# A change to a kernel

A Trainium2 kernel in raw Bass. Each change is traced through the code before it is run; then its result is given, and at the end why.

## The inputs

From the reference program:

~~~python
D_MODEL = 1024
BATCH = 1
SEQ = 256
DEPTH = 2
GRID_W = 64
CTX_LEN = 256
N_MIXERS = 2
N_GDN_LAYERS = (DEPTH + 1) // 2
N_SWA_LAYERS = DEPTH // 2
GDN_HEADS = 8
GDN_DK = D_MODEL // GDN_HEADS
GDN_DV = GDN_DK
GDN_WIDTH = GDN_HEADS * GDN_DK
GDN_CONV = 5
GDN_CHUNK = 64
GDN_IN_WIDTH = 4 * GDN_WIDTH + 4 * GDN_HEADS
SWA_Q_HEADS = 16
SWA_KV_HEADS = 4
SWA_GROUP = SWA_Q_HEADS // SWA_KV_HEADS
SWA_HEAD_DIM = D_MODEL // SWA_Q_HEADS
SWA_Q_WIDTH = SWA_Q_HEADS * SWA_HEAD_DIM
SWA_KV_WIDTH = SWA_KV_HEADS * SWA_HEAD_DIM
WINDOW = 128
ATTN_BLOCK = 128
ROPE_BASE = 10000.0
ROPE_AXIS_DIM = SWA_HEAD_DIM // 2
PEER_HEADS = 8
N_KEYS = 128
N_EXPERTS = N_KEYS * N_KEYS
PEER_TOPK = 16
PEER_D_KEY = 256
PEER_HALF = PEER_D_KEY // 2
PEER_BLOCK = 128
ADA_CHUNKS = 6
RMS_EPS = 1e-6
NEG_INF = -1e30
F32 = jnp.float32
DEPTH_2 = 1
N_MEM = 256
HEAD_DIM = 64
MIX_WIDTH = D_MODEL
POOL_WIDTH = MIX_WIDTH // 4
POOL_WINDOWS = (2, 4, 8, 16)
POOL_GROUP = POOL_WIDTH // len(POOL_WINDOWS)
def setup_inputs(seed=0):
    out = dict(first_inputs(seed))
    for name, value in second_inputs(seed + 1).items():
        if name != "x":
            out[name + "_2"] = value
    return out
def setup_inputs(seed=0):
    import zlib
    import numpy as np
    out = dict(_drawn_inputs(seed))
    spreads = {}
    factors = {'norm1_g': 3.365,
     'gdn_norm_g': 4.044,
     'swa_sinks': 64.0,
     'mlstm_norm_g_2': 3.826,
     'q_norm_g_2': 8.0,
     'k_norm_g_2': 7.686,
     'norm_mem_g_2': 8.0,
     'pool_scale_2': 2.747,
     'norm_ffn_g_2': 3.501}
    for name, (base, spread) in spreads.items():
        noise = np.random.default_rng([zlib.crc32(name.encode()), seed]).standard_normal(out[name].shape)
        drawn = base * np.exp(spread * noise) if base else spread * noise
        out[name] = jnp.asarray(drawn.astype(out[name].dtype))
    for name, factor in factors.items():
        out[name] = (out[name] * factor).astype(out[name].dtype)
    return out
~~~

## The kernel

This version passes the check below. Parts that the changes do not touch are left out, as marked.

~~~python
from contextlib import ExitStack
import numpy as np
import concourse.bass as bass
from concourse import mybir
F32 = mybir.dt.float32
F32R = mybir.dt.float32r
U32 = mybir.dt.uint32
ACT = mybir.ActivationFunctionType
ALU = mybir.AluOpType
AX = mybir.AxisListType
P = 128
D = 1024
DC = D // P
# ... lines 14 to 16 left out
BANK = 512
# ... lines 18 to 34 left out
    def at(self, n):
        return self.base + n
    def done(self, n):
        self.base += n
class Chain:
    def __init__(self, eng, sig):
        self.eng, self.sig, self.n = eng, sig, 0
# ... lines 42 to 47 left out
def constant_arrays():
# ... lines 49 to 51 left out
    out = {
        "ident": np.eye(P),
# ... lines 54 to 93 left out
    out.update(cos_a=cos_a, sin_a=sin_a, swap_a=swap_a, cos_b=cos_b, sin_b=sin_b, swap_b=swap_b)
# ... lines 95 to 107 left out
        self.at, self.n = {}, 0
# ... lines 109 to 121 left out
LATE = ("cos_a", "sin_a", "swap_a", "cos_b", "sin_b", "swap_b", "window", "pool_rc")
DELTA = ("cum_f", "cum_b", "strict_f", "strict_b", "chunk_lo", "chunk_hi") + tuple(
    f"lev{t}{lv}" for lv in range(LEVELS) for t in ("", "T"))
CONSTS = Pack([(k, v.shape[1]) for k, v in constant_arrays().items() if k not in LATE + DELTA])
DELTAS = Pack([(k, v.shape[1]) for k, v in constant_arrays().items() if k in DELTA])
LATER = Pack([(k, v.shape[1]) for k, v in constant_arrays().items() if k in LATE])
class Core:
# ... lines 129 to 133 left out
    def sig(self, name):
        if name not in self.sigs:
            self.sigs[name] = Signal(self.nc, name)
        return self.sigs[name]
# ... lines 138 to 140 left out
    def banks(self, ctx, n, name="ps"):
        self.count += 1
        return ctx.enter_context(self.nc.psum_tensor(f"{name}_{self.count}", [P, n, BANK], F32))
def load(k, pairs):
    s = k.sig("stage_loaded")
    with k.nc.Block() as block:
        @block.sync
        def _(sp):
            for dst, src in pairs:
                sp.dma_start(dst, src).then_inc(s.h, DMA_DONE)
            sp.wait_ge(s.h, s.at(DMA_DONE * len(pairs)))
    s.done(DMA_DONE * len(pairs))
class Arrival:
    def __init__(self, k, pairs):
        self.loaded = k.sig("arrived")
        self.n = DMA_DONE * len(pairs)
        with k.nc.Block() as block:
            @block.sync
            def _(sp):
                for dst, src in pairs:
                    sp.dma_start(dst, src).then_inc(self.loaded.h, DMA_DONE)
# ... lines 162 to 167 left out
class Stream:
    def __init__(self, k, ctx, w, kc, bufs=2):
# ... lines 170 to 175 left out
        self.wb = k.sb(ctx, self.name + "_stream", [bufs, kc, min(BANK, self.n)])
        with k.nc.Block() as block:
            @block.sync
            def _(sp):
                for g in range(min(bufs, -(-self.n // BANK))):
                    self.fetch(sp, g, g)
    def width(self, g):
        return min(self.n - g * BANK, BANK)
    def fetch(self, sp, g, u):
        cols = self.width(g) if isinstance(g, int) else BANK
        sp.dma_start(self.wb[:, u, :, 0:cols], self.src[:, :, bass.ds(g * BANK, cols)]).then_inc(
            self.loaded[u].h, DMA_DONE)
def linear_T(k, hT, kc, T, n, evac, stream, engine="scalar", after=None, beside=None):
    nc = k.nc
    made, psum_free = k.sig("lin_made"), k.sig("lin_psum_free")
    groups = -(-n // BANK)
    whole = n // BANK
    pairs = whole // 2
    per = BANK // P
# ... lines 195 to 280 left out
def norm_T(k, xT, kc, T, out, one, mults, adds=None):
# ... lines 282 to 323 left out
class AdaParams:
    GROUPS = 6 * D // BANK
    TURN = 4
    TURNS = GROUPS // TURN
    def __init__(self, k, ctx, layer, ada_w, params, consts, mod):
        nc = k.nc
        self.layer, self.params, self.mod = layer, params, mod
        self.stacked = CONSTS(consts, "stacked")
        self.src = ada_w.rearrange("(c p) n -> p c n", p=P)
        self.slot = [k.sig(f"ada_slot{n}") for n in range(self.TURN)]
        self.used, self.part_ready, self.turned = (k.sig("ada_" + x) for x in ("used", "part", "turned"))
        self.cs = k.sb(ctx, "c_silu", [DC, 32])
        self.ring = k.sb(ctx, "ada_ring", [self.TURN, DC, BANK])
        self.part = k.sb(ctx, "ada_part", [2, BANK])
# ... lines 338 to 351 left out
    def fetch(self, sp, g):
        sp.dma_start(self.ring[:, g % self.TURN], self.src[:, :, g * BANK:(g + 1) * BANK]).then_inc(self.slot[g % self.TURN].h, DMA_DONE)
# ... lines 354 to 357 left out
    def tensor(self, pe, turn):
        for n in range(self.TURN):
# ... lines 360 to 371 left out
            m.then_inc(self.turned.h, 1)
    def scalar(self, act, turn):
        for g in range(turn * self.TURN, (turn + 1) * self.TURN):
            act.wait_ge(self.used.h, self.used.at(g + 1))
            if g >= 2:
                act.wait_ge(self.turned.h, self.turned.at(g - 1))
            act.activation(self.part[:, g % 2], self.pb[:, g % 2, :], ACT.Copy).then_inc(self.part_ready.h, 1)
    def finish(self, k):
# ... lines 380 to 387 left out
        for s in (self.used, self.part_ready, self.turned):
# ... lines 389 to 437 left out
def normalise_heads(k, vT, heads, T, consts, mean, mult):
    nc = k.nc
    sq, summed, chain, root, spread, used = (k.sig(x) for x in ("nh_sq", "nh_sum", "dve_chain", "nh_root", "nh_spread", "nh_used"))
    row = CONSTS(consts, "one_col")
    rows = slice(0, 16)
    with ExitStack() as ctx:
# ... lines 444 to 447 left out
        with nc.Block() as block:
# ... lines 449 to 457 left out
            def _(pe):
# ... lines 459 to 462 left out
                for h in range(heads):
                    if h >= 4:
                        pe.wait_ge(used.h, used.at(h - 3))
                    sel = CONSTS(consts, "ident")[rows, h:h + 1].broadcast_to([16, P])
# ... lines 467 to 482 left out
def transpose_many(k, jobs, ident):
    nc = k.nc
    turned, even, odd = k.sig("turned"), k.sig("turn_taken_even"), k.sig("turn_taken_odd")
    n = len(jobs)
    with ExitStack() as ctx:
        ps = k.banks(ctx, 4)
        with nc.Block() as block:
            @block.tensor
            def _(pe):
                for i, (_, ins) in enumerate(jobs):
# ... lines 493 to 495 left out
                    for a, x in enumerate(ins):
                        m = pe.transpose(ps[0:x.shape[1], i % 4, a * P:a * P + x.shape[0]], x, ident[0:x.shape[0], 0:x.shape[0]])
                    m.then_inc(turned.h, 1)
# ... lines 499 to 503 left out
            def _(act):
                for i in range(0, n, 2):
                    act.wait_ge(turned.h, turned.at(i + 1))
                    act.activation(jobs[i][0], bank(i), ACT.Copy).then_inc(even.h, 1)
            @block.vector
            def _(dve):
                for i in range(1, n, 2):
                    dve.wait_ge(turned.h, turned.at(i + 1))
                    dve.tensor_copy(jobs[i][0], bank(i)).then_inc(odd.h, 1)
    turned.done(n)
    even.done((n + 1) // 2)
    odd.done(n // 2)
def gdn_gates(k, ab, params, consts, deltas, g, beta, gc, e_rest, beta_eg, chunk_e):
# ... lines 517 to 520 left out
    with ExitStack() as ctx:
# ... lines 522 to 551 left out
        with nc.Block() as block:
            @block.tensor
            def _(pe):
                for t in range(4):
# ... lines 556 to 558 left out
                    pe.matmul(ps[:, 1, 16 * t:16 * t + 16], CONSTS(consts, "pair64"), g[:, t, :], start=True, stop=True)
# ... lines 560 to 579 left out
def gdn_tiles(k, visit, tiles, qT, kT, k_tok, v_tok, consts, deltas, g, beta, gc, e_rest, beta_eg, chunk_e, state, oT, u):
    nc = k.nc
    C = lambda name: DELTAS(deltas, name) if name in DELTAS.at else CONSTS(consts, name)
# ... lines 583 to 594 left out
    with ExitStack() as ctx:
# ... lines 596 to 598 left out
        L = k.sb(ctx, "L", [4, 4, P])
# ... lines 600 to 681 left out
        with ExitStack() as c2:
# ... lines 683 to 686 left out
            with nc.Block() as block:
                @block.tensor
                def _(pe):
                    for lv in range(LEVELS):
                        for q in range(4):
# ... lines 692 to 696 left out
                            for a in range(4):
                                rhs = XT[:, q, a] if lv else C("ident")
# ... lines 699 to 713 left out
                def _(dve):
                    for lv in range(LEVELS):
                        for q in range(4):
# ... lines 717 to 719 left out
                            if lv == 0:
                                dve.tensor_tensor(X[:, q], L[:, q], lev(q, 0, False), ALU.mult).then_inc(k.sig("inv_first").h, 1)
                                dve.wait_ge(k.sig("inv_first").h, k.sig("inv_first").at(q + 1))
                                dve.tensor_tensor(X[:, q], heads4(C("ident")), X[:, q], ALU.subtract).then_inc(x_done.h, 1)
                                dve.wait_ge(z_taken.h, z_taken.at(n + 1))
                                dve.tensor_tensor(XT[:, q], heads4(C("ident")), Z[:, q], ALU.subtract).then_inc(x_done.h, 1)
# ... lines 726 to 739 left out
        vb, kb, kd = dec, decT, L
        wT = k.sb(ctx, "w_T", [4, 4, P])
        uw, v_scaled = k.sig("gd_uw"), k.sig("gd_scaled")
        with ExitStack() as c2:
            ps = k.banks(c2, 8)
            with nc.Block() as block:
                @block.tensor
                def _(pe):
                    for q in range(4):
                        pe.wait_ge(v_scaled.h, v_scaled.at(q + 1))
                        for a in range(4):
                            pe.matmul(ps[:, 2 * q, a * P:a * P + P], XT[:, q, a], vb[:, q, a], start=True, stop=True)
# ... lines 752 to 765 left out
                def _(dve):
                    for q in range(4):
                        hs, _ts = span(q)
                        t = batches[q][1]
                        dve.tensor_tensor(vb[:, q], v_tok[:, t, hs, :], col4(beta, q), ALU.mult)
# ... lines 771 to 779 left out
        with ExitStack() as c2:
# ... lines 781 to 784 left out
            def place(s, q):
                d, t, hg = batches[q]
                half = s if d == 0 else 1 - s
                return d, t, hg, half, slice(64 * half, 64 * half + 64), slice(8 * d + 4 * hg, 8 * d + 4 * hg + 4)
            with nc.Block() as block:
                @block.tensor
                def _(pe):
                    def from_state(n):
                        s, q = units[n]
                        d, t, hg, half, hp, st = place(s, q)
# ... lines 795 to 802 left out
                    for n, (s, q) in enumerate(units):
                        d, t, hg, half, hp, st = place(s, q)
# ... lines 805 to 818 left out
                def _(dve):
                    for n, (s, q) in enumerate(units):
                        d, t, hg, half, hp, st = place(s, q)
# ... lines 822 to 824 left out
                        for a in range(4):
                            cd = chunk_e[:, 2 * t + half, st.start + a:st.start + a + 1]
                            dve.scalar_tensor_tensor(out=state[:, st.start + a, :], in0=state[:, st.start + a, :], scalar=cd,
                                                     in1=stb[:, n % 2, a * P:a * P + P], op0=ALU.mult, op1=ALU.add).then_inc(s_done.h, 1)
                        tok = slice(t * P + 64 * half, t * P + 64 * half + 64)
# ... lines 830 to 841 left out
def gdn_layer(k, hT, xT, params, consts, deltas, mod, W):
    nc = k.nc
    C = lambda name: CONSTS(consts, name)
    with ExitStack() as outer:
        oT = k.sb(outer, "gdn_oT", [8, TALL])
        with ExitStack() as ctx:
# ... lines 848 to 862 left out
            transpose_many(k, jobs, C("ident"))
# ... lines 864 to 866 left out
            transpose_many(k, jobs, C("ident"))
# ... lines 868 to 891 left out
def rms_heads(k, vT, heads, T, one, gain, width=P):
    nc = k.nc
    sq, summed, plus, root, inv = (k.sig(x) for x in ("l2_sq", "l2_sum", "l2_plus", "l2_root", "l2_inv"))
    with ExitStack() as ctx:
        x2 = k.sb(ctx, "rh_x2", [heads, T])
        ps = k.banks(ctx, 8)
        with nc.Block() as block:
# ... lines 899 to 911 left out
            def _(dve):
# ... lines 913 to 915 left out
                for h in range(heads):
# ... lines 917 to 919 left out
                    dve.scalar_tensor_tensor(out=vT[:, h, :], in0=vT[:, h, :], scalar=gain, in1=x2[:, h],
# ... lines 921 to 923 left out
def residual_linear(k, hT, kc, T, xT, stream, mod=None, part=None, x0=0):
    spans = [(0, 0, CTX), (1, CTX, TALL)] if T == TALL else [(1, 0, T)]
    def evac(eng, psum, ch):
        for vec, a, b in spans:
            dst = xT[:, bass.ds(ch, 1), x0 + a:x0 + b].rearrange("p a t -> p (a t)")
            if mod is None:
                m = eng.tensor_tensor(dst, psum[:, a:b], dst, ALU.add)
            else:
                scalar = mod[:, bass.ds(ch + part * DC, 1), vec]
                m = eng.scalar_tensor_tensor(out=dst, in0=psum[:, a:b], scalar=scalar, in1=dst, op0=ALU.mult, op1=ALU.add)
        return m
    linear_T(k, hT, kc, T, D, evac, engine="vector", stream=stream)
def modulated(k, layer, xT, T, out, one, params, mod, gain, part, x0=0):
    nc = k.nc
    with ExitStack() as ctx:
        mult = k.sb(ctx, "mod_mult", [2, DC])
        a0 = PARAMS.at[gain][0] + layer * DC
# ... lines 941 to 955 left out
def peer_select(k, qT, sub, T, consts, selT, ada=None):
    nc = k.nc
    C = lambda name: CONSTS(consts, name)
# ... lines 959 to 961 left out
        k.sig(x) for x in ("pk_scored", "pk_drained", "pk_top", "dve_chain", "pk_shift", "pk_exp", "pk_ready"))
    turned, freed = k.sig("pk_turned"), k.sig("pk_banks_free")
    with ExitStack() as ctx:
# ... lines 965 to 978 left out
        with nc.Block() as block:
            def turn(pe, t):
# ... lines 981 to 983 left out
                for x in range(3):
                    m = pe.transpose(pt[:, 0, x * P:x * P + P], sel[:, x, :], C("ident"))
                m.then_inc(turned.h, 1)
# ... lines 987 to 1006 left out
            def _(act):
# ... lines 1008 to 1014 left out
                for t in range(tiles):
# ... lines 1016 to 1021 left out
                    act.wait_ge(turned.h, turned.at(t + 1))
                    act.activation(selT[:, :, t * P:t * P + P], pt[:, 0, 0:3 * P].rearrange("p (x n) -> p x n", x=3), ACT.Copy).then_inc(freed.h, 1)
            @block.vector
            def _(dve):
# ... lines 1026 to 1049 left out
                for t in range(tiles):
# ... lines 1051 to 1069 left out
                    if t:
                        dve.wait_ge(turned.h, turned.at(t))
# ... lines 1072 to 1091 left out
    turned.done(tiles)
    freed.done(tiles)
    k.sig("pk_ab").done(2 * tiles)
def peer_scatter(k, selT, T, consts, gates):
    nc = k.nc
    C = lambda name: CONSTS(consts, name)
# ... lines 1098 to 1102 left out
    picks, copied = k.sig("sc_picks"), k.sig("sc_copied")
    ind_a = [k.sig("sc_first0"), k.sig("sc_first1")]
    written = [k.sig("sc_written0"), k.sig("sc_written1")]
    with ExitStack() as ctx:
# ... lines 1107 to 1113 left out
        with nc.Block() as block:
# ... lines 1115 to 1144 left out
            def _(act):
                act.sem_inc(taken.h, SETS)
                act.sem_inc(squared.h, 2)
                def copy_picks(turn, at):
                    act.wait_ge(squared.h, squared.at(2) + turn * 2)
                    act.activation(mine[:], selT[:, 0, bass.ds(at, GROUP)], ACT.Copy).then_inc(copied.h, 1)
                def square(turn, b):
                    act.wait_ge(copied.h, copied.at(1) + turn)
# ... lines 1153 to 1185 left out
            def _(sp):
                for tile in range(tiles):
                    sp.wait_ge(taken.h, taken.at(SETS + (tile + 1) * TURNS * SETS))
                    sp.dma_start(gates[:, :, tile * P:tile * P + P].rearrange("i p t -> p i t"), stage[:, tile % 2]).then_inc(written[tile % 2].h, DMA_DONE)
# ... lines 1190 to 1197 left out
    copied.done(tiles * TURNS)
# ... lines 1199 to 1202 left out
def two_terms(k, hT, T, parts, mod, gain):
    nc = k.nc
    spread, high = k.sig("tt_spread"), k.sig("tt_high")
    with nc.Block() as block:
        @block.vector
        def _(dve):
            for c in range(DC):
                dve.tensor_scalar(hT[:, c, 0:T], hT[:, c, 0:T], FAR, None, ALU.mult).then_inc(spread.h, 1)
            dve.tensor_scalar(gain[:], mod[:, 5 * DC:6 * DC, :], UNSTEP, None, ALU.mult)
            for c in range(DC):
                dve.wait_ge(high.h, high.at(c + 1))
                dve.scalar_tensor_tensor(out=parts[:, 1, c], in0=parts[:, 0, c].bitcast(F32), scalar=-STEP, in1=hT[:, c, 0:T],
                                         op0=ALU.mult, op1=ALU.add)
        @block.scalar
        def _(act):
            for c in range(DC):
                act.wait_ge(spread.h, spread.at(c + 1))
                act.activation(parts[:, 0, c], hT[:, c, 0:T], ACT.Copy, scale=1.0 / FAR).then_inc(high.h, 1)
    spread.done(DC)
    high.done(DC)
def experts_wide(k, u, v, gates, h, acc, xT, gain):
    nc = k.nc
    T = TALL
# ... lines 1226 to 1231 left out
    with ExitStack() as ctx:
        ub = k.sb(ctx, "u_stream", [4, DC, P])
        vb = k.sb(ctx, "v_stream", [2, D])
        us = k.sb(ctx, "u_parts", [4, 2, DC, P], F32R)
        vs = k.sb(ctx, "v_parts", [4, 2, D], F32R)
        gb = k.sb(ctx, "g_stream", [4, T])
        act = k.sb(ctx, "acts", [2, T])
        aparts = k.sb(ctx, "act_parts", [8, 2, T], F32R)
        pd = k.banks(ctx, 4, "pd")
        po = k.banks(ctx, 4, "po")
        with nc.Block() as block:
            @block.sync
            def _(sp):
# ... lines 1245 to 1248 left out
                def get_g(s, j, first):
                    if not first:
                        sp.wait_ge(gated.h, s * 4 + gated.at(j - 3))
                    sp.dma_start(gb[:, j], gates[bass.ds(s * 4 + j, 1)].rearrange("a p t -> (a p) t")).then_inc(g_in[j].h, DMA_DONE)
                def get_v(s, j, first):
                    if not first:
                        sp.wait_ge(v_split.h, s * 4 + v_split.at(j - 1))
                    sp.dma_start(vb[:, j % 2], v[bass.ds(s * 4 + j, 1)].rearrange("a p d -> (a p) d")).then_inc(v_in[j % 2].h, DMA_DONE)
# ... lines 1257 to 1279 left out
            def _(pe):
                def first(s, start=False):
                    for j in range(4):
# ... lines 1283 to 1285 left out
                        for c in range(DC):
                            for w in range(2):
                                m = pe.matmul(pd[:, j, 0:T], us[:, j, w, c], h[:, w, c], start=(c + w == 0), stop=(c == DC - 1 and w == 1))
                        m.then_inc(dots.h, 1)
                def second(s, half, start=False):
                    pe.wait_ge(v_split.h, s * 4 + v_split.at(4))
                    pe.wait_ge(a_split.h, s * 4 + a_split.at(4))
                    for c in range(DC):
                        if not (start and c < 4):
                            pe.wait_ge(added.h, s * DC + added.at(c - 3))
                        for j in range(4):
                            for w in range(2):
                                m = pe.matmul(po[:, c % 4, 0:T], vs[:, j, w, c * P:c * P + P], aparts[:, 4 * half + j, w], start=(j + w == 0),
# ... lines 1299 to 1314 left out
            def _(sc):
# ... lines 1316 to 1320 left out
                def high_v(s, j, first=False):
# ... lines 1322 to 1324 left out
                    sc.activation(vs[:, j, 0], vb[:, j % 2], ACT.Copy).then_inc(v_high.h, 1)
                def squash(s, j, first=False):
# ... lines 1327 to 1329 left out
                    sc.activation(act[:, j % 2], pd[:, j, 0:T], ACT.Gelu, scale=UNSTEP).then_inc(squashed.h, 1)
                def high_a(s, half, j, early=False):
# ... lines 1332 to 1334 left out
                    sc.activation(aparts[:, 4 * half + j, 0], act[:, j % 2], ACT.Copy, scale=1.0 / FAR).then_inc(a_high.h, 1)
                def period(s, half, start=False, more=True):
                    for j in range(4):
                        squash(s + 1, j)
                        high_v(s, j, start)
                        high_a(s + 1, half, j, start)
# ... lines 1341 to 1358 left out
            def _(dve):
# ... lines 1360 to 1363 left out
                def low_v(s, j):
                    dve.wait_ge(v_high.h, s * 4 + v_high.at(j + 1))
                    dve.scalar_tensor_tensor(out=vs[:, j, 1], in0=vb[:, j % 2], scalar=FAR / STEP, in1=vs[:, j, 0].bitcast(F32),
# ... lines 1367 to 1372 left out
                def low_a(s, half, j):
                    dve.wait_ge(a_high.h, s * 4 + a_high.at(j + 1))
                    dve.scalar_tensor_tensor(out=aparts[:, 4 * half + j, 1], in0=aparts[:, 4 * half + j, 0].bitcast(F32), scalar=-STEP,
                                             in1=act[:, j % 2], op0=ALU.mult, op1=ALU.add).then_inc(a_split.h, 1)
                def add(s, c, start):
                    dve.wait_ge(outs.h, s * DC + outs.at(c + 1))
                    if start:
                        dve.tensor_copy(acc[:, c], po[:, c % 4, 0:T]).then_inc(added.h, 1)
                    else:
                        dve.wait_ge(added.h, s * DC + added.at(c + 1 - DC))
                        dve.tensor_tensor(acc[:, c], acc[:, c], po[:, c % 4, 0:T], ALU.add).then_inc(added.h, 1)
                def period(s, half, start=False, more=True):
                    for j in range(4):
                        gate(s + 1, j)
                        low_v(s, j)
                        low_a(s + 1, half, j)
# ... lines 1389 to 1407 left out
                    add(31, c, False)
                for c in range(DC):
                    dve.wait_ge(added.h, added.at(LAST * DC + c + 1))
                    for vec, a, b in ((0, 0, CTX), (1, CTX, TALL)):
                        dve.scalar_tensor_tensor(out=xT[:, c, a:b], in0=acc[:, c, a:b], scalar=gain[:, c, vec:vec + 1],
                                                 in1=xT[:, c, a:b], op0=ALU.mult, op1=ALU.add)
    for x in (*u_in, *g_in):
        x.done(N_SUPER * DMA_DONE)
    for x in v_in:
        x.done(2 * N_SUPER * DMA_DONE)
    for x in (u_high, u_split, v_high, v_split, dots, squashed, gated, a_high, a_split):
# ... lines 1419 to 1429 stand in the diff
    g_in = [k.sig(f"px_g_in{n}") for n in range(RAW)]
    TURNS = NK // TURN
    with ExitStack() as ctx:
        ub = k.sb(ctx, "u_stream", [RAW, DC, P])
        vb = k.sb(ctx, "v_stream", [RAW, D])
        gb = k.sb(ctx, "g_stream", [RAW, T])
        us = k.sb(ctx, "u_parts", [RING, 2, DC, P], F32R)
# ... lines 1437 to 1442 stand in the diff
            @block.sync
            def _(sp):
                def get(n, j, first):
                    if not first:
                        sp.wait_ge(u_split.h, n + u_split.at(j + 1 - RAW))
                    sp.dma_start(ub[:, j], u[bass.ds(n + j, 1)].rearrange("a p c e -> p (a c) e")).then_inc(u_in[j].h, DMA_DONE)
                    if not first:
                        sp.wait_ge(gated.h, n + gated.at(j + 1 - RAW))
                    sp.dma_start(gb[:, j], gates[bass.ds(n + j, 1)].rearrange("a p t -> (a p) t")).then_inc(g_in[j].h, DMA_DONE)
                    if not first:
                        sp.wait_ge(v_split.h, n + v_split.at(j + 1 - RAW))
                    sp.dma_start(vb[:, j], v[bass.ds(n + j, 1)].rearrange("a p d -> (a p) d")).then_inc(v_in[j].h, DMA_DONE)
# ... lines 1455 to 1459 left out
            @block.tensor
            def _(pe):
                def first(n, j, early):
                    pe.wait_ge(u_split.h, n + u_split.at(j + 1))
                    if not early:
                        pe.wait_ge(squashed.h, n + squashed.at(j + 1 - RING))
                    for c in range(DC):
                        for w in range(2):
                            m = pe.matmul(pd[:, j % RING, 0:T], us[:, j % RING, w, c], h[:, w, c], start=(c + w == 0), stop=(c == DC - 1 and w == 1))
                    m.then_inc(dots.h, 1)
                def second(n, j, start=False, stop=False):
# ... lines 1471 to 1480 stand in the diff
                    if j >= 2:
                        second(0, j - 2, start=(j == 2))
                with pe.Fori(1, TURNS) as i:
                    for j in range(TURN):
                        first(i * TURN, j, False)
# ... lines 1486 to 1491 stand in the diff
                    t = j // RAW
                    sc.wait_ge(u_in[j % RAW].h, n * (DMA_DONE // RAW) + u_in[j % RAW].at(DMA_DONE * (t + 1)))
                    if not early:
                        sc.wait_ge(dots.h, n + dots.at(j + 1 - RING))
                    sc.activation(us[:, j % RING, 0], ub[:, j % RAW], ACT.Copy).then_inc(u_high.h, 1)
                def squash(n, j, early):
                    sc.wait_ge(dots.h, n + dots.at(j + 1))
                    if not early:
                        sc.wait_ge(a_split.h, n + a_split.at(j + 1 - RING))
                    sc.activation(act[:, j % RING], pd[:, j % RING, 0:T], ACT.Gelu, scale=UNSTEP).then_inc(squashed.h, 1)
                def high_v(n, j, early):
# ... lines 1503 to 1505 left out
                    sc.activation(vs[:, j % RING, 0], vb[:, j], ACT.Copy).then_inc(v_high.h, 1)
                def high_a(n, j):
                    sc.wait_ge(gated.h, n + gated.at(j + 1))
                    sc.activation(aparts[:, j % RING, 0], act[:, j % RING], ACT.Copy, scale=1.0 / FAR).then_inc(a_high.h, 1)
# ... lines 1510 to 1526 left out
            def _(dve):
# ... lines 1528 to 1536 left out
                def low_v(n, j):
                    dve.wait_ge(v_high.h, n + v_high.at(j + 1))
                    dve.scalar_tensor_tensor(out=vs[:, j % RING, 1], in0=vb[:, j], scalar=FAR / STEP, in1=vs[:, j % RING, 0].bitcast(F32),
                                             op0=ALU.mult, op1=ALU.subtract).then_inc(v_split.h, 1)
                def low_a(n, j):
                    dve.wait_ge(a_high.h, n + a_high.at(j + 1))
                    dve.scalar_tensor_tensor(out=aparts[:, j % RING, 1], in0=aparts[:, j % RING, 0].bitcast(F32), scalar=-STEP,
# ... lines 1544 to 1546 left out
                        low_u(n, j + 2)
                    gate(n, j)
                    low_v(n, j)
                    low_a(n, j)
                for j in range(2):
                    low_u(0, j)
                for j in range(TURN):
                    step(0, j)
                with dve.Fori(1, TURNS - 1) as i:
                    for j in range(TURN):
                        step(i * TURN, j)
# ... lines 1558 to 1569 stand in the diff
    nc = k.nc
    one = CONSTS(consts, "one")
    x0 = TALL - T
    with ExitStack() as ctx:
        selT = k.sb(ctx, "sel_T", [3, T])
        with ExitStack() as c2:
            qT = k.sb(c2, "peer_qT", [2 * PH, T])
            sub = k.sb(c2, "sub_keys", [2 * PH, NK])
            def evac(eng, psum, ch):
                return eng.activation(qT[:, bass.ds(ch, 1), :].rearrange("p a t -> p (a t)"), psum, ACT.Copy)
            with ExitStack() as c3:
# ... lines 1581 to 1586 left out
                ada = AdaParams(k, c2, layer + 1, W[f"ada_w{layer + 1}"], params, consts, next_mod)
                peer_select(k, qT, sub, T, consts, selT, ada)
                ada.finish(k)
            else:
                peer_select(k, qT, sub, T, consts, selT)
        peer_scatter(k, selT, T, consts, gates)
    with ExitStack() as ctx:
        parts = k.sb(ctx, "h_parts", [2, DC, T], F32R)
        gain = k.sb(ctx, "peer_gain", [DC, 2])
        two_terms(k, hT, T, parts, mod, gain)
        u, v = W[f"peer_u{layer}"], W[f"peer_v{layer}"]
# ... lines 1598 to 1604 stand in the diff
    with ExitStack() as ctx:
        t = k.sb(ctx, "rope_t", [T])
        ps = k.banks(ctx, 2)
        with nc.Block() as block:
            @block.tensor
            def _(pe):
                for c in range(chunks):
                    if c >= 2:
                        pe.wait_ge(freed.h, freed.at(c - 1))
                    pe.matmul(ps[:, c % 2, 0:T], swap, vT[:, c, :], start=True, stop=True).then_inc(swapped.h, 1)
# ... lines 1615 to 1626 left out
def attend(k, units, nk, scale, ident):
# ... lines 1628 to 1633 left out
    turned, copied, outed, taken = (k.sig("at_" + x) for x in ("turned", "copied", "outed", "taken"))
    with ExitStack() as ctx:
# ... lines 1636 to 1641 left out
        with nc.Block() as block:
            @block.tensor
            def _(pe):
                for t in range(N + 3):
# ... lines 1646 to 1651 left out
                    if 0 <= n < N:
                        pe.wait_ge(normed.h, normed.at(n + 1))
                        if n >= 2:
                            pe.wait_ge(copied.h, copied.at(n - 1))
                        for b in range(nb):
                            m = pe.transpose(tb[:, n % 2, b * P:b * P + P], s[:, n % RING, b * P:b * P + P], ident)
                        m.then_inc(turned.h, 1)
                    n = t - 3
                    if n >= 0:
                        _, _, vs, out, _, _ = units[n]
                        pe.wait_ge(copied.h, copied.at(n + 1))
# ... lines 1663 to 1665 left out
                        rows = slice(p0, p0 + vs[0].shape[1])
                        for b in range(nb):
                            m = pe.matmul(ob[rows, n % 2, 0:P], vs[b], pT[:, n % 2, b * P:b * P + P], start=(b == 0), stop=(b == nb - 1))
                        m.then_inc(outed.h, 1)
            @block.vector
            def _(dve):
                for t in range(N + 1):
                    if t < N:
                        mask, sink = units[t][4:6]
                        dve.wait_ge(scored.h, scored.at(t + 1))
                        if t >= RING:
                            dve.wait_ge(turned.h, turned.at(t - RING + 1))
# ... lines 1678 to 1703 left out
            def _(act):
                for t in range(N + 3):
# ... lines 1706 to 1712 left out
                    if 0 <= n < N:
                        act.wait_ge(turned.h, turned.at(n + 1))
                        if n >= 2:
                            act.wait_ge(outed.h, outed.at(n - 1))
                        act.activation(pT[:, n % 2], tb[:, n % 2, 0:nk], ACT.Copy).then_inc(copied.h, 1)
# ... lines 1718 to 1723 left out
    for x in (scored, scaled, maxed, neg, expd, inv, normed, turned, copied, outed, taken):
# ... lines 1725 to 1727 left out
def swa_layer(k, hT, xT, params, consts, later, tables, mod, W):
    with ExitStack() as ctx:
# ... lines 1730 to 1733 left out
        def evac(dst):
            def one_chunk(eng, psum, ch):
                return eng.activation(dst[:, bass.ds(ch, 1), :].rearrange("p a t -> p (a t)"), psum, ACT.Copy)
            return one_chunk
        with ExitStack() as c2:
# ... lines 1739 to 1741 left out
            modulated(k, 1, xT, TALL, hT, CONSTS(consts, "one"), params, mod, "norm1_g", 0)
# ... lines 1743 to 1747 left out
        L = lambda name: LATER(later, name)
# ... lines 1749 to 1752 left out
        for j in range(8):
            for e in range(2):
                half = slice(64 * e, 64 * e + 64)
                kv = 2 * (j // 4) + e
                for qt in range(2):
                    qs = slice(qt * P, qt * P + P)
                    units.append((qT[half, j, qs], kT[half, j // 4, :], [v[:, b, kv * AD:kv * AD + AD] for b in range(4)],
                                  (oT[half, j, qs], 64 * e), L("window")[:, qt * TALL:(qt + 1) * TALL],
                                  sinks[:, 2 * j + e:2 * j + e + 1]))
        attend(k, units, TALL, AD ** -0.5, CONSTS(consts, "ident"))
        residual_linear(k, oT, DC, SEQ, xT, w_out, mod, 2, x0=CTX)
MH = 4
def pool_mixer(k, uT, catT, pw, params, later):
# ... lines 1766 to 1769 left out
    LEN = SEQ + 2 * PAD
    rc = LATER(later, "pool_rc").rearrange("p (c t) -> p c t", c=2)
    with ExitStack() as ctx:
        sums = k.sb(ctx, "pool_sums", [5, 2, LEN])
# ... lines 1774 to 1776 left out
        with nc.Block() as block:
            @block.vector
            def _(dve):
                link = Chain(dve, chain)
                link(dve.memset(sums[:], 0.0))
                link(dve.tensor_copy(sums[:, 0, :, mid], uT))
                for n, (back, on) in enumerate(((1, 0), (1, 1), (2, 2), (4, 4))):
                    a, b = 8, LEN - 8
                    link(dve.tensor_tensor(sums[:, n + 1, :, a:b], sums[:, n, :, a - back:b - back], sums[:, n, :, a + on:b + on], ALU.add))
                for g in range(4):
                    half = slice(64 * (g % 2), 64 * (g % 2) + 64)
                    c = g // 2
                    link(dve.tensor_tensor(d[half, c], sums[half, g + 1, c, mid], rc[half, c], ALU.mult))
                    link(dve.tensor_tensor(d[half, c], d[half, c], uT[half, c], ALU.subtract))
                link.end()
        with nc.Block() as block:
            @block.tensor
            def _(pe):
                for c in range(2):
                    for h in range(2):
                        half = slice(64 * h, 64 * h + 64)
                        m = pe.matmul(ps[half, c, 0:SEQ], pw[half, c], d[half, c], start=True, stop=True)
# ... lines 1799 to 1805 left out
def mlstm_mixer(k, qkT, oT, v_tok, gates, catT, params, consts):
    nc = k.nc
    chain, achain = k.sig("dve_chain"), k.sig("act_chain")
    C = lambda name: CONSTS(consts, name)
# ... lines 1810 to 1830 left out
    with ExitStack() as ctx:
# ... lines 1832 to 1850 left out
        def gates1(dve, link):
            gb = PARAMS(params, "gate_b").rearrange("p (a n) -> p a n", a=1).broadcast_to([P, 2, 16])
            link(dve.tensor_tensor(gates[:], gates[:], gb, ALU.add))
            link(dve.tensor_copy(li[:], gates[:, :, 0:8]))
            link(dve.tensor_scalar(lf[:], gates[:, :, 8:16], 0.0, None, ALU.min))
            link(dve.tensor_scalar(tmp[:], gates[:, :, 8:16], 0.0, None, ALU.max))
# ... lines 1857 to 1870 left out
        with ExitStack() as c2:
# ... lines 1872 to 1879 left out
            def gates3(dve, link):
# ... lines 1881 to 1883 left out
                for q in range(4):
                    link(dve.tensor_tensor(rd[:, q], flat4(C("ident")), wide(cols(r, q)), ALU.mult))
            dve_block(gates3)
        transpose_many(k, [(k_tok[:, t], [qkT[:, 2 + c, t * P:t * P + P] for c in range(2)]) for t in range(2)], C("ident"))
        with ExitStack() as c2:
            rb, qb = k.banks(c2, 4, "rb"), k.banks(c2, 4, "qb")
            with nc.Block() as block:
                @block.tensor
                def _(pe):
# ... lines 1893 to 1895 left out
                    for q, (d, t) in enumerate(batches):
                        ts = slice(t * P, t * P + P)
                        for h in range(MH):
                            half = slice(64 * (h % 2), 64 * (h % 2) + 64)
                            pe.matmul(qb[:, 2 * (q // 2) + h % 2, (2 * (q % 2) + h // 2) * P:(2 * (q % 2) + h // 2 + 1) * P], qkT[half, h // 2, ts], qkT[half, 2 + h // 2, ts], start=True, stop=True)
# ... lines 1901 to 1940 left out
        transpose_many(k, [(aT[:, q], [dm[:, q, h] for h in range(MH)]) for q in range(4)], C("ident"))
        with ExitStack() as c2:
            ps = k.banks(c2, 8)
            with nc.Block() as block:
                @block.tensor
                def _(pe):
# ... lines 1947 to 1949 left out
                    for d in range(2):
                        t = batches[2 * d][1]
                        for h in range(MH):
                            half = slice(64 * (h % 2), 64 * (h % 2) + 64)
                            pe.matmul(ps[half, 4, H * (2 * d + h // 2):H * (2 * d + h // 2) + H], wk[:, d, h // 2, half], v_ext[:, t, h, :], start=True, stop=True)
            dve_block(lambda dve, link: link(dve.tensor_copy(ct[:].rearrange("p d c n -> p (d c n)"), ps[:, 4, 0:4 * H])))
            with nc.Block() as block:
                @block.tensor
                def _(pe):
                    for d in range(2):
                        t = batches[2 * d + 1][1]
                        for h in range(MH):
                            half = slice(64 * (h % 2), 64 * (h % 2) + 64)
                            pe.matmul(ps[:, 4 + 2 * d + h % 2, H * (h // 2):H * (h // 2) + H], qkT[half, h // 2, t * P:t * P + P], ct[half, d, h // 2], start=True, stop=True)
# ... lines 1964 to 1994 left out
        transpose_many(k, [(yT[:, :, t * P:t * P + P], [y[:, t, 2 * c:2 * c + 2, :].rearrange("p h n -> p (h n)") for c in range(2)]) for t in range(2)], C("ident"))
# ... lines 1996 to 2026 left out
def mixer_layer(k, xT, pool_w, params, consts, later, tables, W, experts):
    C = lambda name: CONSTS(consts, name)
    L = lambda name: LATER(later, name)
    x2 = xT[:, :, CTX:TALL]
    with ExitStack() as ctx:
# ... lines 2032 to 2055 left out
        for j in range(4):
            for e in range(2):
                half = slice(64 * e, 64 * e + 64)
                for qt in range(2):
                    qs = slice(qt * P, qt * P + P)
                    units.append((aq[half, j, qs], ak[half, 0, :], [tok[:, b, 272 + AD * e:272 + AD * e + AD] for b in range(2)],
                                  (catT[half, 4 + j, qs], 64 * e), None, None))
        attend(k, units, SEQ, AD ** -0.5, C("ident"))
        residual_linear(k, catT, DC, SEQ, xT, w_out, x0=CTX)
def memory_layer(k, xT, params, consts, W):
    C = lambda name: CONSTS(consts, name)
    with ExitStack() as ctx:
# ... lines 2068 to 2071 left out
        def evac(dst):
            def one_chunk(eng, psum, ch):
                return eng.activation(dst[:, bass.ds(ch, 1), :].rearrange("p a t -> p (a t)"), psum, ACT.Copy)
# ... lines 2075 to 2092 left out
        attend(k, units, SEQ, P ** -0.5, C("ident"))
        residual_linear(k, oT, 4, SEQ, xT, w_out, x0=CTX)
# ... lines 2095 to 2097 left out
GU_TILES = 2 * FF // BANK
# ... lines 2099 to 2101 left out
def moe_route(k, hT, consts, W, xsT, scatter):
    nc = k.nc
    C = lambda name: CONSTS(consts, name)
    chain = k.sig("dve_chain")
    with ExitStack() as ctx:
# ... lines 2107 to 2112 left out
        at = k.sb(ctx, "gate_at", [CAP], U32)
# ... lines 2114 to 2139 left out
        transpose_many(k, [(affT[0:NE, t * P:t * P + P], [aff[:, t, :]]) for t in range(2)]
                       + [(h_tok[:, t, 512 * b:512 * b + 512].rearrange("p (a n) -> p a n", n=P),
                           [hT[:, 4 * b + a, t * P:t * P + P] for a in range(4)]) for t in range(2) for b in range(2)], C("ident"))
        def pick(dve, link):
# ... lines 2144 to 2149 left out
            own = C("ident")[e, 0:NE].rearrange("p (a n) -> p a n", n=1).broadcast_to([NE, NE, CAP])
# ... lines 2151 to 2165 left out
        transpose_many(k, [(scatter[:, g, t * P:t * P + P], [hotg[:, t, g * P:g * P + P]]) for g in range(4) for t in range(2)], C("ident"))
# ... lines 2167 to 2182 left out
class ExpertStream:
    def __init__(self, k, ctx, gate_up, down):
        self.gate_up, self.down = gate_up, down
        self.slot = [k.sig(f"moe_slot{n}") for n in range(W_RING)]
        self.ring = k.sb(ctx, "moe_ring", [W_RING, 8 * BANK])
# ... lines 2188 to 2196 left out
def moe_experts(k, xsT, y, consts, stream):
# ... lines 2198 to 2202 left out
    stacked = CONSTS(consts, "stacked")
    with ExitStack() as ctx:
        xs = k.sb(ctx, "moe_xs", [2, DC, CAP])
        part = k.sb(ctx, "moe_part", [2, BANK])
        act_s = k.sb(ctx, "moe_silu", [BANK])
        hid = k.sb(ctx, "moe_hidden", [BANK])
        dpart = k.sb(ctx, "moe_down_part", [2, BANK])
        pb = k.banks(ctx, 2, "pb")
        pg = k.banks(ctx, 2, "pg")
        pd = k.banks(ctx, 2, "pd")
        py = k.banks(ctx, 2, "py")
        with nc.Block() as block:
# ... lines 2215 to 2230 left out
            def _(pe):
                pe.sem_inc(reduced.h, 2)
                with pe.Fori(0, NE // 4) as i:
                    for u in range(4):
# ... lines 2235 to 2258 left out
                        for g in range(DOWN_TILES):
# ... lines 2260 to 2262 left out
                            for b in range(2):
                                for j in range(4):
                                    a = 4 * g + j
                                    m = pe.matmul(pd[32 * j:32 * j + 32, b, :], hid[:, a * CAP:a * CAP + CAP], w[:, j, b * BANK:(b + 1) * BANK],
# ... lines 2267 to 2289 left out
            def _(dve):
                dve.sem_inc(hidden.h, 2)
                with dve.Fori(0, NE // 4) as i:
                    for u in range(4):
# ... lines 2294 to 2298 left out
                        dve.tensor_copy(dpart[:], pd[:]).then_inc(down_part.h, 1)
# ... lines 2300 to 2308 left out
def moe_layer(k, xT, params, consts, W, stream):
    nc = k.nc
    C = lambda name: CONSTS(consts, name)
# ... lines 2312 to 2336 left out
def program(nc, W, out):
# ... lines 2338 to 2340 left out
    with ExitStack() as ctx:
        consts = k.sb(ctx, "consts", [CONSTS.n])
        params = k.sb(ctx, "params", [PARAMS.n])
        xT = k.sb(ctx, "xT", [DC, TALL])
        x2 = xT[:, :, CTX:TALL]
        C = lambda name: CONSTS(consts, name)
# ... lines 2347 to 2374 left out
def host_arrays(inputs):
# ... lines 2376 to 2392 left out
    consts = constant_arrays()
    out = {
        "xT": np.concatenate([f["ctx"][0], f["x"][0]], 0).T.reshape(DC, P, TALL).transpose(1, 0, 2),
        "params": np.concatenate([par[n] for n, _ in PARAM_WIDTHS], 1),
        "consts": np.concatenate([consts[n] for n in CONSTS.at], 1),
# ... lines 2398 to 2411 left out
def host_rest(inputs, out):
# ... lines 2413 to 2427 left out
    out["moe_gu"] = gu.reshape(NE, DC, P, GU_TILES, BANK).transpose(0, 3, 2, 1, 4).reshape(NE, GU_TILES, P, DC * BANK)
# ... lines 2429 to 2450 left out
~~~

## The check

Each version is built for the chip and then run in the instruction-level simulator with its race detector on. The run must end, and the outputs must be finite and agree with the reference within bounds. A version can fail by a data race, a semaphore race, a deadlock, NaN or inf, wrong values, a read of memory that it has not written, or a refusal by the build. The simulator fills memory that was never written with NaN and refuses most reads of bytes that still belong to an earlier tile. The race detector takes semaphore waits and drains, with what follows from them, as order. Queue order serves between TensorE's matmuls and transposes, except in the row-tile case below; on another engine it does not order a compute instruction's write after an earlier compute instruction's read, whatever the distance. It also counts as data races, when nothing orders them, two engines on one PSUM bank and 32-partition quadrant, reads included; two matmuls from different row tiles of one tiling mode into one bank and quadrant; and two Pool instructions in which different Q7 cores both read or both write the same 16 partitions, the cores being counted from each operand's start partition. A wait on an engine's compute instruction covers its earlier compute instructions. Most reads of SBUF or PSUM bytes last written under another tensor's name are refused, padding included.

## Change 1, to the kernel above

~~~diff
--- before.py
+++ after.py
@@ -1419,11 +1419,12 @@
         x.done(NK)
     outs.done(N_SUPER * DC)
     added.done(N_SUPER * DC)
-def experts_narrow(k, u, v, gates, h, xT, gain):
+def experts_narrow(k, u, v, gates, h, xT, gain, ident):
     nc = k.nc
     T = SEQ
     names = ("u_high", "u_split", "v_high", "v_split", "dots", "gelu", "gated", "act_high", "act_split", "outs")
     u_high, u_split, v_high, v_split, dots, squashed, gated, a_high, a_split, outs = (k.sig("px_" + x) for x in names)
+    copied, turned = k.sig("px_copied"), k.sig("px_turned")
     RAW, RING, TURN = 8, 4, 8
     u_in = [k.sig(f"px_u_in{n}") for n in range(RAW)]
     v_in = [k.sig(f"px_v_in{n}") for n in range(RAW)]
@@ -1437,6 +1438,7 @@
         vs = k.sb(ctx, "v_parts", [RING, 2, D], F32R)
         act = k.sb(ctx, "acts", [RING, T])
         aparts = k.sb(ctx, "act_parts", [RING, 2, T], F32R)
+        sums = vb[:, 0:2]
         pd = k.banks(ctx, 4, "pd")
         po = k.banks(ctx, 4, "po")
         with nc.Block() as block:
@@ -1471,10 +1473,11 @@
                     r = j % RING
                     pe.wait_ge(v_split.h, n + v_split.at(j + 1))
                     pe.wait_ge(a_split.h, n + a_split.at(j + 1))
-                    for c in range(DC):
+                    for t in range(T // P):
                         for w in range(2):
-                            m = pe.matmul(po[:, c // 2, (c % 2) * T:(c % 2) * T + T], vs[:, r, w, c * P:c * P + P], aparts[:, r, w],
-                                          start=(start and w == 0 and c % 2 == 0), stop=(stop and w == 1 and c % 2 == 1))
+                            for half in range(2):
+                                m = pe.matmul(po[:, 2 * t + half], aparts[:, r, w, t * P:t * P + P], vs[:, r, w, half * BANK:half * BANK + BANK],
+                                              start=(start and w == 0), stop=(stop and w == 1))
                     m.then_inc(outs.h, 1)
                 for j in range(TURN):
                     first(0, j, j < RING)
@@ -1486,6 +1489,13 @@
                         second(i * TURN, j - 2)
                 second(NK - TURN, TURN - 2)
                 second(NK - TURN, TURN - 1, stop=True)
+                for t in range(T // P):
+                    for c in range(DC):
+                        if c % 4 == 0:
+                            pe.wait_ge(copied.h, copied.at(2 * t + c // 4 + 1))
+                        m = pe.transpose(pd[:, c // 2, (c % 2) * T + t * P:(c % 2) * T + t * P + P], sums[:, t, c * P:c * P + P], ident)
+                        if t:
+                            m.then_inc(turned.h, 1)
             @block.scalar
             def _(sc):
                 def high_u(n, j, early):
@@ -1558,12 +1568,17 @@
                 for j in range(TURN):
                     step(NK - TURN, j, True)
                 dve.wait_ge(outs.h, outs.at(NK))
+                for n in range(4):
+                    dve.tensor_copy(sums[:, n // 2, (n % 2) * BANK:(n % 2) * BANK + BANK], po[:, n]).then_inc(copied.h, 1)
                 for c in range(DC):
                     dst = xT[:, c, CTX:TALL]
-                    dve.scalar_tensor_tensor(out=dst, in0=po[:, c // 2, (c % 2) * T:(c % 2) * T + T], scalar=gain[:, c, 1:2],
+                    dve.wait_ge(turned.h, turned.at(c + 1))
+                    dve.scalar_tensor_tensor(out=dst, in0=pd[:, c // 2, (c % 2) * T:(c % 2) * T + T], scalar=gain[:, c, 1:2],
                                              in1=dst, op0=ALU.mult, op1=ALU.add)
     for x in (*u_in, *v_in, *g_in):
         x.done(TURNS * DMA_DONE)
+    copied.done(4)
+    turned.done(DC)
     for x in (u_high, u_split, v_high, v_split, dots, squashed, gated, a_high, a_split, outs):
         x.done(NK)
 def peer_layer(k, layer, xT, T, hT, params, consts, mod, W, gates, next_mod=None):
@@ -1598,7 +1613,7 @@
         if T == TALL:
             experts_wide(k, u, v, gates, parts, hT, xT, gain)
         else:
-            experts_narrow(k, u, v, gates, parts, xT, gain)
+            experts_narrow(k, u, v, gates, parts, xT, gain, CONSTS(consts, "ident"))
 def rope(k, vT, chunks, T, swap, cos, sin):
     nc = k.nc
     swapped, freed, chain = k.sig("rope_swapped"), k.sig("rope_free"), k.sig("dve_chain")
~~~

### Trace

1. The hunks in order.
 - `experts_narrow` gains an argument `ident` and two semaphores, `px_copied` and `px_turned`.
 - `sums = vb[:, 0:2]` is a view over slots 0 and 1 of `v_stream`, [128, 2, 1024] fp32.
 - `second` swaps operands: `aparts` slices of 128 columns become stationary, `vs` halves of 512 columns become moving, and the output is `po[:, 2 * t + half]`.
 - The tensor block gains 16 transposes from `sums` into `pd`, after the last `second`. They wait on `copied`, and `turned` rises only for `t` = 1.
 - The vector block gains four copies `po[:, n]` to `sums`, then a wait on `turned` before each residual op, which now reads `pd`.
 - `copied.done(4)`, `turned.done(DC)`, and the call passes `CONSTS(consts, "ident")`.

2. `second`, shapes and banks. T = 256, so `t` is 0 or 1, `half` is 0 or 1, and the banks are 0, 1, 2, 3 of `po`. Stationary `aparts[:, r, w, t * P:t * P + P]` is 128 experts by 128 tokens. Moving `vs[:, r, w, half * BANK:...]` is 128 experts by 512 features. The output is 128 tokens by 512 fp32, exactly one 2 KiB bank. Both operands are F32R. The Trainium skill, in its PSUM page, allows one matmul output up to one bank. Legal.

3. Accumulation flags. The passing code put two groups in a bank, so it started only on `c % 2 == 0`. Now each bank holds one group. `second(0, 0, start=True)` starts each of the four banks at w = 0, and w = 1 adds. A middle call has both flags false and adds. The last call stops at w = 1 in each bank. No start clears another group's bits. The sum over experts, w = 0 and w = 1 included, is the transpose of the earlier result. `m` is the matmul t = 1, w = 1, half = 1, the last of the call, so `outs` still rises once per block and reaches NK.

4. Can the copies into `sums` overwrite `vb` while something reads it? Slots 0 and 1 are last read by `high_v` on ScalarE and `low_v` on VectorE. VectorE queue order does not order a write after its own earlier read. The path is: `low_v` waits `v_high`, then increments `v_split`. TensorE runs `pe.wait_ge(v_split.h, n + v_split.at(j + 1))` up to the last block and increments `outs`, and VectorE runs `dve.wait_ge(outs.h, outs.at(NK))`. Both reads are thus complete before the first copy. The last refill of the slots precedes those reads: slot reuse is gated by `v_split`, but the wait in `high_v` on `v_in` stands in left-out lines. The bytes are written under the name `v_stream` and read under it, so no foreign-name read arises.

5. Copies. n = 0: `po[:, 0]` to `sums[:, 0, 0:512]`. n = 1: bank 1 to `sums[:, 0, 512:1024]`. n = 2 and 3 fill `sums[:, 1]`. This matches bank = 2t + half. TensorE no longer writes `po` after `outs` reaches NK, so these reads meet no writer there.

6. Transpose waits. t = 0, c = 0 waits `copied` 1 and c = 4 waits 2. t = 1, c = 0 waits 3 and c = 4 waits 4. Chunks 0 to 3 read features 0 to 511, chunks 4 to 7 the rest. Each read is covered by its copy. Four increments, `done(4)`: consistent. No cycle arises: VectorE issues all four copies before its first wait on `turned`.

7. Can the first transposes hit `pd` while ScalarE still reads it for Gelu? The last `second` waits `a_split` for the last block. `low_a` waits `a_high`, and `high_a` follows `squash` of that block through `gated` on the same ScalarE queue. A wait on an engine's compute instruction covers its earlier compute instructions, so the Gelu reads are finished. Closed by `pe.wait_ge(a_split.h, n + a_split.at(j + 1))`.

8. Layout in `pd`. Chunk c, token tile t goes to bank c // 2, columns (c % 2) * 256 + 128 * t. Chunk 0: bank 0, columns 0-127 and 128-255. Chunk 1: bank 0, columns 256-383 and 384-511. Chunk 7: bank 3, columns 256-511. The reader takes `pd[:, c // 2, (c % 2) * T:(c % 2) * T + T]`, the matching 256 tokens. The values would be right. A transpose overwrites and nothing accumulates, so cleared bits do no harm. All are fp32.

9. Who shares a bank between the transposes and the residual ops? Increments: the t = 1 transpose of chunk c brings `turned` to c + 1. VectorE waits for that value.
 - c = 0: the t = 1 transpose of chunk 0 finishes, `turned` = 1. VectorE passes `dve.wait_ge(turned.h, turned.at(c + 1))` and reads bank 0, columns 0-255, all 128 partitions.
 - TensorE's next instruction is the t = 1 transpose of chunk 1, writing bank 0, columns 384-511, all 128 partitions. Its only possible wait is under `if c % 4 == 0`, false for c = 1. It waits for nothing from VectorE.
 - In the other direction, VectorE's read has waited only for `turned` 1, not 2.

10. Is there any indirect order for that pair? The last VectorE event TensorE waited for is `copied` 3, at t = 1, c = 0. That copy precedes the residual ops. TensorE waits later only at c = 4, on `copied` 4, also a copy. So the read of bank 0 for chunk 0 and the write of bank 0 for chunk 1 are unordered. The columns are disjoint, but the Trainium skill, in its PSUM page, says collisions go by bank and 32-partition quadrant, at any columns, and asks for semaphores by bank. All four quadrants are shared.

11. The other pairs. c = 2 with 3 share bank 1, c = 4 with 5 bank 2, and c = 6 with 7 bank 3. Each has the same gap: the even chunk's read starts one transpose before its bank is complete. For odd c the next transpose is in another bank and no conflict occurs. At t = 0 VectorE reads only `po` banks, separate from `pd`.

12. Remaining places. `turned` totals 8, `done(DC)` = 8. Each residual op writes a different `xT` chunk, read and written in place as before. `ident` is 128 by 128 fp32 from `consts`, loaded for other transposes. No SBUF tensor is added, and PSUM stays at eight banks.

13. Weighing. Operands, values, flags, counts and the reuse of `vb` hold. The fault is the missing order between the VectorE read of `pd` bank c // 2 for even c and the TensorE transpose of chunk c + 1 into that bank. It is absent from the semaphore graph on every schedule, four times over. The forecast is a data race report for a PSUM bank conflict, first on bank 0 of `pd`.

Verdict before the run: it fails with a data race (chance of passing: 5 in 100).

### Result

The version failed with a data race.

~~~text
PsumBankConflict: PSUM bank conflict (core 0): DVE READ(pd_225) and the earlier PE WRITE(pd_225) both use PSUM bank 0, partitions 0-31, and nothing orders them: the earlier instruction is PE instruction #11338 and engine DVE is only synchronized with PE instructions through #11337.
Prior Instruction I-15595 :  PE Matmult out=[dt.float32@pd_225_set+384:[[2048, 128], [1, 128]]] in=[dt.float32@consts_1_set:[[849, 128], [1, 128]], dt.float32@v_stream_219_set+1152:[[8192, 128], [1, 128]]] start_tensor_calc=True stop_tensor_calc=True is_transpose=True tile_size=(128, 128) tile_position=(0, 0)  update:S[px_turned]++1
Current Instruction I-16175 : DVE TensorScalarPtr wait:S[px_turned]>=1 out=[dt.float32@xT_3_set+256:[[4096, 128], [1, 256]]] in=[dt.float32@pd_225_set:[[2048, 128], [1, 256]], dt.float32@peer_gain_217_set+1:[[16, 128], [1, 1]], dt.float32@xT_3_set+256:[[4096, 128], [1, 256]]] op0=AluOpType.mult reverse0=False op1=AluOpType.add reverse1=False apply_transpose=False is_tensor_scalar_addr=False is_scalar_tensor_tensor=True is_tensor_tensor_scan=False negate_second_output=False 
~~~

## Trying a fix

Steps 9 to 11 found this fault. I-16175 is the chunk 0 residual op waiting `px_turned` 1; I-15595 is chunk 1's second transpose, at `pd_225` column 384, PE #11338, one past the synchronized #11337. The vector wait must count both chunks of a bank.

~~~diff
--- before.py
+++ after.py
@@ -1573,5 +1573,5 @@
                 for c in range(DC):
                     dst = xT[:, c, CTX:TALL]
-                    dve.wait_ge(turned.h, turned.at(c + 1))
+                    dve.wait_ge(turned.h, turned.at(c // 2 * 2 + 2))
                     dve.scalar_tensor_tensor(out=dst, in0=pd[:, c // 2, (c % 2) * T:(c % 2) * T + T], scalar=gain[:, c, 1:2],
                                              in1=dst, op0=ALU.mult, op1=ALU.add)
~~~

The waits become 2, 2, 4, 4, 6, 6, 8, 8, so every transpose into a bank is complete before VectorE reads it, and later transposes go to other banks. The total stays 8, matching `turned.done(DC)`, and TensorE waits for nothing after the copies, so no deadlock arises. Memory is unchanged. The remaining risk is a second fault hidden by the first, in the left-out waits around `v_stream` or in the values. Chance of passing: 91 in 100.

The patched version passed the check.

The run confirms the counts: a wait for both chunks of a bank closes the conflict in the simulator, and no second fault showed; the patched version was not run on a chip. The patch cures the fault with one line and keeps the swapped operands, `sums` and the transposes. It gives up only the unsafe overlap of an even chunk's residual op with the next chunk's transpose. The sentence that the vector wait must count both chunks is too strict: a wait in TensorE for an even chunk's residual op before the next chunk's transpose would also order the pair.

## Why change 1 failed

The rule that decides the case is the check's: two engines on one PSUM bank and 32-partition quadrant need an order between them, reads included, whatever the columns.

Before the change, VectorE read `po` only after `outs` reached NK, when TensorE had no write left there.

A chip would be exposed too: the Trainium skill's PSUM page says a TensorE write meeting a VectorE read in one bank and quadrant raises `PSUM_COLLISION` and can return wrong data. That the two overlap in time is likely, not run.

The trace in hindsight. The forecast was right. Step 9 decided it, by running `turned` = 1 against chunk 1's transpose into bank 0; step 10 then ruled out an indirect order through `copied`, and both hold. Step 4 left the `v_in` wait of `high_v` to unprinted lines. The patched version keeps the swapped operands, the `sums` view and the copies, so in the simulator it settles the doubts of steps 2 to 8 on shapes, flags, reuse of `vb` and layout. Step 11's three other bank pairs are not named by the message, but the patched waits of 4, 6 and 8 cover them.

To carry over. When a result moves to a PSUM bank that holds several chunks and a semaphore counts the chunks, check that each read by another engine is ordered, before or after, against every write into the same bank and quadrant, not only against those into its own columns.
